# A change to a kernel

A Trainium2 kernel in raw Bass. Each change is traced through the code before it is run; then its result is given, and at the end why.

## The inputs

From the reference program:

~~~python
D_MODEL = 2048
BATCH = 1
SEQ = 1024
DEPTH = 1
DEC_BATCH = 8
DEC_SEQ = 1
PAST_LEN = 1024
PAGE_SIZE = 128
N_META = 16
POOL_WINDOWS = (2, 4, 8, 16)
N_POOL_GROUPS = len(POOL_WINDOWS)
POOL_W = D_MODEL // 2
POOL_GROUP = POOL_W // N_POOL_GROUPS
POOL_PAD = max(POOL_WINDOWS) - 1
ATTN_W = D_MODEL // 2
HEAD_DIM = 128
N_HEADS = ATTN_W // HEAD_DIM
N_KV_HEADS = 2
GQA_GROUP = N_HEADS // N_KV_HEADS
N_IDX_HEADS = 16
IDX_DIM = 64
TOPK_MAX = 256
Q_BLOCK = 128
D_MIX = POOL_W + ATTN_W
SPLIT_WIDTHS = (POOL_W, POOL_W, N_HEADS * HEAD_DIM, N_KV_HEADS * HEAD_DIM, N_KV_HEADS * HEAD_DIM,
                ATTN_W, N_IDX_HEADS * IDX_DIM, IDX_DIM, N_IDX_HEADS)
D_IN_PROJ = sum(SPLIT_WIDTHS)
RMS_EPS = 1e-6
kernel_name = 'hymba_pool_dsa_alibi_step'
_drawn_inputs = setup_inputs
def setup_inputs(seed: int = 0) -> dict:
    key = jax.random.key(seed)
    ks = jax.random.split(key, 14)
    n_pages = PAST_LEN // PAGE_SIZE
    n_used = DEC_BATCH * n_pages
    n_phys = n_used + max(1, n_used // 4)
    nrm = jax.random.normal
    page_table = jax.random.permutation(ks[0], n_phys)[:n_used].reshape(DEC_BATCH, n_pages).astype(jnp.int32)
    return {
        'x_prompt': nrm(ks[1], (BATCH, SEQ, D_MODEL), jnp.float32),
        'x_sample': nrm(ks[2], (DEC_BATCH, DEC_SEQ, D_MODEL), jnp.float32),
        'cache_k': nrm(ks[3], (DEPTH, n_phys, PAGE_SIZE, N_KV_HEADS, HEAD_DIM), jnp.float32),
        'cache_v': nrm(ks[4], (DEPTH, n_phys, PAGE_SIZE, N_KV_HEADS, HEAD_DIM), jnp.float32),
        'cache_idx_k': nrm(ks[5], (DEPTH, n_phys, PAGE_SIZE, IDX_DIM), jnp.float32),
        'state_pool': nrm(ks[6], (DEPTH, DEC_BATCH, POOL_PAD, POOL_W), jnp.float32),
        'page_table': page_table,
        'meta_tokens': nrm(ks[7], (N_META, D_MODEL), jnp.float32),
        'norm_g': 1.0 + 0.1 * nrm(ks[8], (DEPTH, D_MODEL), jnp.float32),
        'w_in': nrm(ks[9], (DEPTH, D_MODEL, D_IN_PROJ), jnp.float32) * D_MODEL ** -0.5,
        'w_pool': nrm(ks[10], (DEPTH, N_POOL_GROUPS, POOL_GROUP, POOL_GROUP), jnp.float32) * POOL_GROUP ** -0.5,
        'pool_scale': 1.0 + 0.1 * nrm(ks[11], (DEPTH, POOL_W), jnp.float32),
        'w_out': nrm(ks[12], (DEPTH, D_MIX, D_MODEL), jnp.float32) * D_MIX ** -0.5,
        'final_norm_g': 1.0 + 0.1 * nrm(ks[13], (D_MODEL,), jnp.float32),
    }
def setup_inputs(seed=0):
    import zlib
    import numpy as np
    out = dict(_drawn_inputs(seed))
    spreads = {}
    factors = {}
    for name, (base, spread) in spreads.items():
        noise = np.random.default_rng([zlib.crc32(name.encode()), seed]).standard_normal(out[name].shape)
        drawn = base * np.exp(spread * noise) if base else spread * noise
        out[name] = jnp.asarray(drawn.astype(out[name].dtype))
    for name, factor in factors.items():
        out[name] = (out[name] * factor).astype(out[name].dtype)
    return out
~~~

## The kernel

This version passes the check below. Parts that the changes do not touch are left out, as marked.

~~~python
from contextlib import ExitStack
import concourse.bass as bass
import numpy as np
from concourse import mybir
F32 = mybir.dt.float32
F32R = mybir.dt.float32r
I32 = mybir.dt.int32
ALU = mybir.AluOpType
ACT = mybir.ActivationFunctionType
AX = mybir.AxisListType
D = 2048
META, SEQ, NSAMP = 16, 1024, 8
# ... lines 13 to 17 left out
HEADS, KVH, HD = 8, 2, 128
IH, ID = 16, 64
PAST, PAGE, NPAGES = 1024, 128, 8
# ... lines 21 to 23 left out
C_U, C_ZP, C_Q, C_K, C_V, C_ZA, C_QI, C_KI, C_WI = np.cumsum(
    [0, POOLW, POOLW, HEADS * HD, KVH * HD, KVH * HD, HEADS * HD, IH * ID, ID]).tolist()
# ... lines 26 to 34 left out
BANK = 512
# ... lines 36 to 39 left out
NPROB = 3
# ... lines 41 to 49 left out
def banks(width):
    return [(c, min(BANK, width - c)) for c in range(0, width, BANK)]
# ... lines 52 to 54 left out
def constants():
# ... lines 56 to 61 left out
    c[32:40, K_TQ + NTILE - 1] = -PAST
# ... lines 63 to 72 left out
def build(nc, io):
# ... lines 74 to 87 left out
    with ExitStack() as top:
        def sem(name):
            return top.enter_context(nc.semaphore(name))
        def sb(name, shape, dt=F32, ctx=top):
            return ctx.enter_context(nc.sbuf_tensor(name, shape, dt))
        ps = top.enter_context(nc.psum_tensor("ps", [128, 8, BANK], F32))
        psf = ps[:, :, :].rearrange("p b c -> p (b c)")
        cst = sb("cst", [128, K_S])
        ident = cst[:, K_ID:K_ID + 128]
        pages = sb("pages", [1, NSAMP * NPAGES], I32)
        with ExitStack() as c1:
            wslot = sb("wslot", [128, 4, NPAGES, KVH * HD], F32, c1)
        wraw = sb("wraw", [128, 4, HALF, 128])
        whi = sb("whi", [128, 2, HALF, 128], F32R)
        wlo = sb("wlo", [128, 2, HALF, 128], F32R)
        with ExitStack() as c1:
            akh = sb("akh", [128, KVH, L], F32R, c1)
            akl = sb("akl", [128, KVH, L], F32R, c1)
            kvtok = sb("kvtok", [128, NTILE, 2 * KVH * HD], F32, c1)
# ... lines 107 to 112 stand in the diff
            slot = sb("slot", [128, 2, NPAGES, KVH * HD], F32, c1)
            with ExitStack() as c2:
                prob = sb("prob", [128, NPROB, 4, L], F32, c2)
# ... lines 116 to 126 stand in the diff
        with ExitStack() as c1:
            late = sb("late", [128, 2 * KT, T], F32, c1)
        ahi = sb("ahi", [128, KT, T], F32R)
        alo = sb("alo", [128, KT, T], F32R)
        with ExitStack() as c1:
            xt = sb("xt", [128, 3, D], F32, c1)
# ... lines 133 to 138 left out
        with ExitStack() as c1:
            with ExitStack() as c2:
                fh6 = sb("fh6", [128, 6, D], F32, c2)
            with ExitStack() as c2:
                orow = sb("orow", [128, 4, T], F32, c2)
            with ExitStack() as c2:
                under = sb("under", [128, 6 * D], F32, c2)
                fst = sb("fst", [128, 10, NTILE], F32, c2)
        score = sb("score", [128, sum(keys_of(i) for i in TOPK_TILES)])
        m8 = sb("m8", [128, len(TOPK_TILES), 8])
        with ExitStack() as c1:
# ... lines 150 to 153 left out
            with ExitStack() as c2:
                rsc = sb("rsc", [128, PAST + 1], F32, c2)
                ikt = sb("ikt", [128, PAST + 1], F32, c2)
            khi = sb("khi", [128, L], F32R, c1)
            klo = sb("klo", [128, L], F32R, c1)
            with ExitStack() as c2:
                qst = sb("qst", [128, 2, IH // 2, 128], F32R, c2)
                qraw = sb("qraw", [128, IH // 2, 128], F32, c2)
                relub = sb("relub", [128, L], F32, c2)
            with ExitStack() as c2:
                qbd = sb("qbd", [128, 4, 128], F32, c2)
                iload1 = sb("iload1", [128, NPAGES, 2, ID], F32, c2)
                beside = sb("beside", [128, 4, 128], F32, c2)
                iload0 = sb("iload0", [128, NPAGES, 2, ID], F32, c2)
        with ExitStack() as c1:
# ... lines 169 to 171 left out
            pw = sb("pw", [128, 2, GROUP], F32, c1)
            pu = sb("pu", [128, 2, T], F32, c1)
            pt = sb("pt", [128, 2, T], F32, c1)
            with ExitStack() as c2:
                pz = sb("pz", [128, 2, T], F32, c2)
            ulast = sb("ulast", [128, POOLW // 128, PAD + NSAMP], F32, c1)
# ... lines 178 to 183 stand in the diff
            osb = sb("osb", [128, 2, 4, 128], F32, c1)
            knew = sb("knew", [128, KVH, NSAMP], F32, c1)
            qsamp = sb("qsamp", [128, HEADS, NSAMP], F32, c1)
            zsamp = sb("zsamp", [128, HEADS, NSAMP], F32, c1)
            ast = sb("ast", [128, 3, NPROB, 4], F32, c1)
            sst64 = sb("sst64", [64, 3], F32, c1)
            osamp = sb("osamp", [128, HEADS, NSAMP], F32, c1)
            vtail = sb("vtail", [128, KVH, T - 128 * (NTILE - 1)], F32, c1)
            with ExitStack() as c2:
                kin = sb("kin", [128, KVH, T], F32, c2)
            with ExitStack() as c2:
                vnew = sb("vnew", [1, NSAMP * KVH * HD], F32, c2)
        dead = late[:, :, 0:BANK]
# ... lines 197 to 203 left out
        S = {}
        for name in ("cst_in", "g_in", "x_in0", "x_in1", "x_in2", "x_sq", "x_rms", "x_sqrt", "x_scaled", "x_scaled_rest",
                     "x_turned", "a_hi", "a_lo", "w_in0", "w_in1", "w_in2", "w_in3", "w_hi", "w_lo", "w_used",
                     "evac", "stored0", "stored1", "small", "pages_in", "state_in", "ul_in", "ul_turned", "ul_kept", "ul_out", "st_summed", "st_kept", "psg_kept",
                     "p_in", "p_mixed", "p_mm", "p_scaled", "p_gated", "p_stored", "pool_step",
                     "spos_in", "kin_in", "vin_in", "aq_in0", "aq_in1", "az_in0", "az_in1",
                     "kvtok_kept0", "kvtok_kept1", "kv_out", "kv_turned", "gated", "o_stored0", "o_stored1",
                     "pv_mm", "vnew_in", "sv_used", "so_copied", "so_turned", "ck_in0", "ck_in1", "cv_in0", "cv_in1", "cv0_in4",
                     "cv0_in5", "cv0_in6", "cv0_in7", "cv1_in4", "cv1_in5", "cv1_in6", "cv1_in7",
                     "sgated", "os_stored", "o_in0", "o_in1", "o_in2", "o_in3", "o_hi", "o_lo",
# ... lines 214 to 220 stand in the diff
                     "ik0_in0", "ik0_in1", "ik1_in0", "ik1_in1", "ik_turned", "ik_copied", "qb_ready", "slogits", "srelu", "ssum", "ssum_kept",
                     "wcol_in", "ikn_in", "maxed", "taken", "outs"):
            S[name] = sem(name)
        block = top.enter_context(nc.Block())
        B_MAIN = 1 + NQI
        B_OUT = B_MAIN + NMAIN
# ... lines 227 to 247 left out
        def load_block(q, n, src, width=128, i=None, guard=True):
            for s in range(2):
                load_half(q, n, s, src, width, 0 if i is None else i, guard)
        def split_hi(act, n, s, width=128, i=None, first=False):
            p = pair(n)
            add1, add4 = (0, 0) if i is None else (i, 4 * i)
# ... lines 254 to 257 left out
            nc.scalar.activation(hi[:, s, :, 0:width], wraw[:, 2 * p + s, :, 0:width],
                                 ACT.Copy).then_inc(S["w_hi"], 1)
        def split_lo(dve, n, s, width=128, i=None):
            p = pair(n)
            add = 0 if i is None else 4 * i
            dve.wait_ge(S["w_hi"], 2 * n + s + 1 + add)
            hi, lo = (whi, wlo) if n else (khi0, klo0)
            nc.vector.tensor_tensor(lo[:, s, :, 0:width], wraw[:, 2 * p + s, :, 0:width],
                                    hi[:, s, :, 0:width].bitcast(F32), ALU.subtract).then_inc(S["w_lo"], 1)
        def project(pe, n, width=128, i=None, first=False):
            add2, add4 = (0, 0) if i is None else (2 * i, 4 * i)
# ... lines 269 to 277 left out
        def step(n, a, width=128, chunks=None):
            s, k = divmod(a, HALF)
            hi, lo = (whi, wlo) if n else (khi0, klo0)
            for w, parts in ((hi, (ahi, alo)), (lo, (ahi,))):
                for m in parts:
                    for c in range(len(chunks_of(n))) if chunks is None else chunks:
                        t0, tn = chunks_of(n)[c]
                        last = nc.tensor.matmul(ps[0:width, 3 * pair(n) + c, 0:tn], w[:, s, k, 0:width],
                                                m[:, a, t0:t0 + tn],
                                                start=(a == 0 and w is hi and m is ahi),
                                                stop=(a == KT - 1 and w is lo))
# ... lines 289 to 338 left out
        def step_dve(dve, n, a):
            if weights_at(n, a) is not None:
                split_lo(dve, n + 1, weights_at(n, a))
        def logit_column(u, w):
            return 1536 if u % 2 == 0 else 3072 - (w - 2 * BANK if w > 2 * BANK else 0)
        def relu_of(u):
            return relua if u % 2 == 0 else relub
        def load_index_keys(q, j, half):
# ... lines 347 to 352 left out
            first = half * NPAGES // 2
            for b in range(2):
                for k, page in enumerate(page_ids(q, 2 * j + b, first, NPAGES // 2)):
# ... lines 356 to 360 left out
        def final_rows(t):
            if t < 6:
                return fh6[:, t, :].rearrange("p (s c) -> p s c", c=BANK)
# ... lines 364 to 370 left out
        def load_pages(q, src, dst, b, half, arrived):
            first = half * NPAGES // 2
            for k, page in enumerate(page_ids(q, b, first, NPAGES // 2)):
                q.dma_start(dst[:, first + k, :], src[0, bass.ds(page, 1), :, :, :].rearrange("o s d e -> (o s) (d e)")
                            ).then_inc(S[arrived], 16)
        def load_keys(q, b, half):
            if b == 6:
                q.wait_ge(S["p_turned"], blocks_to(len(AUNITS)))
                q.wait_ge(S[f"ck_in{half}"], 8 * 6 * NPAGES)
            load_pages(q, ck, key_slot(b), b, half, f"ck_in{half}")
        def load_values(q, b, half):
            if b >= 4:
                q.wait_ge(S["sk_turned"], KVH * (b + 1))
# ... lines 384 to 389 left out
        def evacuate(act, n, width=128, i=None, func=None, first=False, stored=True, scale=1.0):
            p = parity(n)
            add1, add4 = (0, 0) if i is None else (i, 4 * i)
# ... lines 393 to 395 left out
            f = func or ACT.Copy
# ... lines 397 to 405 left out
        def store_block(act, n, dst, width=128, i=None):
            p = parity(n)
            add2 = 0 if i is None else 2 * i
# ... lines 409 to 411 left out
        ATILES = [8, 7, 6, 5, 4, 3, 2, 1, 0]
        AUNITS = [(i, g) for i in ATILES for g in range(KVH)]
        NHEAD = 4 * len(AUNITS)
        LAG = 7
        def back_blocks(k):
            if k < LAG or k >= NHEAD + LAG:
                return []
            v, r = divmod(k - LAG, 4)
            return [(v, j) for j in quarter(AUNITS[v][0], r)]
        def qbuf(u):
            return (u // KVH) % 2
# ... lines 423 to 429 stand in the diff
            return 7 if u % 2 == 0 else 2
        def blocks_to(u):
            return sum(i + 1 for i, _ in AUNITS[:u])
        def dist_of(i):
            if i in SOFF:
                return score_of(i)
            return dist01[:, 128 * (i * (i + 1) // 2):128 * (i * (i + 1) // 2) + keys_of(i)]
        def page_ids(q, b, first=0, count=NPAGES):
            at = b * NPAGES + first
# ... lines 439 to 442 left out
        def _(sp):
# ... lines 444 to 488 left out
            for what, *x in indexer_order():
                if what == "head" and x[0] % (IH // 2) == 0 and x[0] // (IH // 2) + 1 < len(QUNITS):
                    load_query(x[0] // (IH // 2) + 1)
                if what == "step" and weights_at(*x) is not None and x[0] + 2 < B_MAIN + NX:
# ... lines 493 to 496 left out
            def load_new_keys(j):
                if j:
                    sp.wait_ge(S["slogits"], j)
                with nc.allow_non_contiguous_dma(reason="one new key"):
                    for b in range(2):
                        sp.dma_start(ikt[64 * b:64 * b + 64, PAST:PAST + 1],
# ... lines 503 to 571 left out
            for u, (i, g) in enumerate(AUNITS):
# ... lines 573 to 583 left out
                if u == len(AUNITS) - 2:
                    sp.wait_ge(S["p_turned"], blocks_to(len(AUNITS)))
# ... lines 586 to 600 left out
            for k in range(4, KT):
                if k == POOLW // 128:
# ... lines 603 to 607 left out
                    for p in range(2):
                        sp.wait_ge(S[f"o_stored{p}"], 16 * len(AUNITS[p::2]))
# ... lines 610 to 647 left out
        def _(act):
            def turned_hi(i):
                for q in range(4):
                    act.wait_ge(S["x_turned"], 4 * i + q + 1)
                    c = cols_of(i)
                    nc.scalar.activation(ahi[:, 4 * q:4 * q + 4, 128 * i:128 * i + c],
                                         ps[:, TBANKS[q], :].rearrange("p (k t) -> p k t", k=4)[:, :, 0:c],
                                         ACT.Copy).then_inc(S["a_hi"], 1)
# ... lines 656 to 685 left out
            nc.scalar.activation(khi[:, :], relub[:, :], ACT.Copy).then_inc(S["ki_hi"], 1)
            def query_hi(n):
# ... lines 688 to 692 left out
                nc.scalar.activation(qst[:, n % 2, :, 0:c], qraw[:, :, 0:c], ACT.Copy).then_inc(S["q_hi"], 1)
            query_hi(0)
            act.wait_ge(S["ki_lo"], 1)
            for what, *x in indexer_order():
# ... lines 697 to 709 left out
                nc.scalar.activation(relu_of(u)[0:rows, 0:w], psf[0:rows, o:o + w], ACT.Relu).then_inc(S["relu_done"], 1)
            for what, *x in samples_order():
                if what == "step":
                    step_act(act, *x)
                if what == "turn":
# ... lines 715 to 718 left out
                    nc.scalar.activation(ikt[:, 0:PAST], psf[:, 3072:3072 + PAST], ACT.Copy).then_inc(S["ik_copied"], 1)
# ... lines 720 to 733 left out
            nc.scalar.activation(ulrow[:, :], psf[0:PAD + NSAMP, 3072:4096], ACT.Copy).then_inc(S["ul_kept"], 1)
            act.wait_ge(S["st_summed"], 1)
            nc.scalar.activation(sst[:, :, :], psf[:, 3072:3072 + 64].rearrange("p (c b) -> p c b", b=NSAMP),
                                 ACT.Copy).then_inc(S["st_kept"], 1)
# ... lines 738 to 740 left out
            def pool_group(g, i2, func, first=False, heads=None):
                for q in range(4):
# ... lines 743 to 748 left out
                    if q == 0:
# ... lines 750 to 753 left out
                        nc.scalar.activation(psg[:, :], psc[:, bass.ds(g * 2, 2)], ACT.Copy).then_inc(S["psg_kept"], 1)
# ... lines 755 to 768 left out
            pool_group(0, 0, ACT.Copy, first=True, heads=0)
            with act.Fori(1, 2) as g:
                pool_group(g, g * 2, ACT.Copy, heads=4)
            with act.Fori(2, groups - 1) as g:
                pool_group(g, g * 2, ACT.Copy)
# ... lines 774 to 806 left out
            nc.scalar.activation(akh[:, :, :], kin[:, :, 0:L], ACT.Copy).then_inc(S["ak_hi"], 1)
            def query_parts(s):
# ... lines 809 to 812 left out
                nc.scalar.activation(qh[:, s % 2, :, 0:c], qin[:, s % 2, :, 0:c], ACT.Copy).then_inc(S["aq_hi"], 1)
            query_parts(0)
            nc.scalar.activation(knew[:, :, :], kin[:, :, L:T], ACT.Copy).then_inc(S["knew_kept"], 1)
            for i in range(0, NTILE, 2):
                n = cols_of(i)
                act.wait_ge(S["kv_turned"], i + 1)
                nc.scalar.activation(kvtok[0:n, i, :], ps[0:n, i % 6, :], ACT.Copy).then_inc(S["kvtok_kept0"], 1)
            t = 0
            for k in range(NHEAD + LAG):
                for v, j in back_blocks(k):
                    i = AUNITS[v][0]
                    act.wait_ge(S["p_turned"], t + 1)
# ... lines 825 to 828 left out
                    nc.scalar.activation(pts[0:kn, t % 2, 0:w], ps[0:kn, 5 + t % 2, 0:w], ACT.Copy
# ... lines 830 to 833 left out
                if 1 <= k <= NHEAD:
                    u, r = divmod(k - 1, 4)
                    n, w = rows_of(AUNITS[u][0]), keys_of(AUNITS[u][0])
                    act.wait_ge(S["amax"], k)
                    x = prob[0:n, u % NPROB, r, 0:w]
                    h = 4 * AUNITS[u][1] + r
                    nc.scalar.activation(x, x, ACT.Exp, bias=ast[0:n, 0, u % NPROB, r:r + 1], scale=slope(h),
                                         accum_out=ast[0:n, 1, u % NPROB, r:r + 1]).then_inc(S["aexp"], 1)
                if k % 2 and 3 <= k < NHEAD + 2:
                    u, r = divmod(k - 2, 4)
                    n, w = rows_of(AUNITS[u][0]), keys_of(AUNITS[u][0])
                    act.wait_ge(S["inverse"], (k - 1) // 2)
                    x = prob[0:n, u % NPROB, r, 0:w]
                    nc.scalar.activation(x, x, ACT.Copy, scale=ast[0:n, 2, u % NPROB, r:r + 1]).then_inc(S["normed1"], 1)
            def operand_hi(k):
                act.wait_ge(S[f"o_in{k % 4}"], 16 * (k // 4 + 1))
                nc.scalar.activation(ohi[:, k, :], orow[:, k % 4, :], ACT.Copy).then_inc(S["o_hi"], 1)
            for m in range(NSAMP * KVH):
                b, g = divmod(m, KVH)
                act.wait_ge(S["sk_turned"], m + 1)
                if m == 0:
# ... lines 855 to 862 stand in the diff
                if m in (8, 10, 12, 14):
                    operand_hi((m - 8) // 2)
            act.wait_ge(S["smax"], 1)
            nc.scalar.activation(sprob[:, :], sprob[:, :], ACT.Exp, bias=sst64[:, 0:1],
                                 scale=cst[0:64, K_SLOPE:K_SLOPE + 1],
                                 accum_out=sst64[:, 1:2]).then_inc(S["sexp"], 1)
            for s in range(2):
                split_hi(act, B_OUT, s)
            act.wait_ge(S["sp_turned"], 1)
            nc.scalar.activation(spt[:, 0:NPAGES, :], ps[:, 3, :].rearrange("p (j r) -> p j r", r=64), ACT.Copy)
            nc.scalar.activation(spt[0:1, NPAGES, :], ps[0:1, 4, 0:64], ACT.Copy).then_inc(S["spt_copied"], 1)
            for j in range(NSAMP // 2):
                act.wait_ge(S["sv_used"], 2 * j + 2)
                nc.scalar.activation(sout[:, j, :], ps[0:HEADS, SAMPLE_BANKS[j], :], ACT.Copy).then_inc(S["so_copied"], 1)
# ... lines 877 to 879 left out
            def out_evacuate(u):
# ... lines 881 to 887 left out
                nc.scalar.activation(to, banks_, ACT.Copy).then_inc(S["evac"], 1)
# ... lines 889 to 936 left out
            nc.scalar.activation(x, x, ACT.Copy, scale=fst[:, 9, t:t + 1]).then_inc(S["f_act"], 1)
# ... lines 938 to 941 left out
        def _(dve):
            tick = [0]
            def chain(ins):
                tick[0] += 1
                ins.then_inc(S["small"], 1)
                dve.wait_ge(S["small"], tick[0])
            dve.wait_ge(S["cst_in"], 16)
            def turned_lo(i):
                for q in range(4):
# ... lines 951 to 953 left out
                    nc.vector.tensor_tensor(alo[:, 4 * q:4 * q + 4, out],
                                            ps[:, TBANKS[q], :].rearrange("p (k t) -> p k t", k=4)[:, :, 0:c],
                                            ahi[:, 4 * q:4 * q + 4, out].bitcast(F32),
                                            ALU.subtract).then_inc(S["a_lo"], 1)
# ... lines 958 to 995 left out
            nc.vector.tensor_tensor(klo[:, :], relub[:, :], khi[:, :].bitcast(F32),
                                    ALU.subtract).then_inc(S["ki_lo"], 1)
            def query_lo(n):
# ... lines 999 to 1003 left out
                nc.vector.tensor_tensor(qst[64:128, n % 2, :, 0:c], qraw[64:128, :, 0:c],
                                        qst[64:128, n % 2, :, 0:c].bitcast(F32), ALU.subtract).then_inc(S["q_lo"], 1)
            query_lo(0)
            dve.wait_ge(S["score_init"], 1)
            for what, *x in indexer_order():
# ... lines 1009 to 1021 left out
                nc.vector.scalar_tensor_tensor(out=out, in0=relu_of(u)[0:rows, 0:keys_of(i)],
                                               scalar=wsc[0:rows, i, 8 * h + k:8 * h + k + 1], in1=out,
                                               op0=ALU.mult, op1=ALU.add).then_inc(S["scored"], 1)
# ... lines 1025 to 1068 left out
            chain(nc.vector.memset(last8[32:40, PAST + 1:L], NEG_MASK))
# ... lines 1070 to 1087 left out
            for t in TOPK_TILES:
                n = 128 if t < NTILE - 1 else 40
                x = score_of(t)[0:n, :]
                chain(nc.vector.tensor_scalar(x, x, (NEG_TAKEN + NEG_MASK) / 2, NEG_BIAS, ALU.is_gt, ALU.mult))
                chain(nc.vector.scalar_tensor_tensor(out=x, in0=x, scalar=cst[0:n, K_TQ + t:K_TQ + t + 1],
                                                     in1=spos[0:n, 0:keys_of(t)], op0=ALU.add, op1=ALU.add))
            for t in range(FIRST_TOPK):
                nc.vector.tensor_scalar(dist_of(t), spos[:, 0:keys_of(t)], cst[:, K_TQ + t:K_TQ + t + 1], None,
                                        ALU.add).then_inc(S["dist_made"], 1)
            dve.wait_ge(S["ak_hi"], 1)
            nc.vector.tensor_tensor(akl[:, :, :], kin[:, :, 0:L], akh[:, :, :].bitcast(F32),
                                    ALU.subtract).then_inc(S["ak_lo"], 1)
            def query_rest(s):
                dve.wait_ge(S["aq_hi"], s + 1)
                c = cols_of(ATILES[s])
                nc.vector.tensor_tensor(ql[:, s % 2, :, 0:c], qin[:, s % 2, :, 0:c],
                                        qh[:, s % 2, :, 0:c].bitcast(F32), ALU.subtract).then_inc(S["aq_lo"], 1)
# ... lines 1105 to 1111 left out
            dve.wait_ge(S["dist_masked"], FIRST_TOPK)
            def normalize(u, r):
                i, g = AUNITS[u]
                n, w = rows_of(i), keys_of(i)
                dve.wait_ge(S["aexp"], 4 * u + r + 1)
                inverse = nc.vector.reciprocal(ast[0:n, 2, u % NPROB, r:r + 1], ast[0:n, 1, u % NPROB, r:r + 1])
                if r % 2:
                    inverse.then_inc(S["inverse"], 1)
                    return
                chain(inverse)
                x = prob[0:n, u % NPROB, r, 0:w]
                nc.vector.tensor_scalar(x, x, ast[0:n, 2, u % NPROB, r:r + 1], None, ALU.mult).then_inc(S["normed0"], 1)
            def gate(u):
                i, g = AUNITS[u]
                n = rows_of(i)
                if g == 0:
                    dve.wait_ge(S[f"az_in{qbuf(u)}"], 16 * (u // KVH // 2 + 1))
                if u == 0:
                    nc.vector.tensor_copy(zsamp[:, :, :], zin[:, 0, :, TAIL:TAIL + NSAMP])
                dve.wait_ge(S["pv_mm"], blocks_to(u + 1))
                if u >= 2:
                    dve.wait_ge(S[f"o_stored{u % 2}"], 16 * (u // 2))
                nc.vector.tensor_tensor(osb[:, u % 2, :, 0:n],
                                        ps[:, out_bank(u), 0:4 * n].rearrange("p (h t) -> p h t", h=4),
                                        zin[:, qbuf(u), 4 * g:4 * g + 4, 0:n], ALU.mult).then_inc(S["gated"], 1)
            for k in range(NHEAD):
                u, r = divmod(k, 4)
                i, g = AUNITS[u]
                n, w = rows_of(i), keys_of(i)
                dve.wait_ge(S["aqk"], k + 1)
                if u >= NPROB and r == 0:
                    dve.wait_ge(S["p_turned"], blocks_to(u - NPROB + 1))
# ... lines 1144 to 1146 left out
                nc.vector.tensor_tensor_reduce(x, dist_of(i)[0:n, :], psf[0:n, o:o + w], 1.0, NEG_TAKEN, ALU.add,
                                               ALU.max, peak).then_inc(S["abias"], 1)
                dve.wait_ge(S["abias"], k + 1)
                nc.vector.tensor_scalar(peak, peak, -slope(4 * g + r), None, ALU.mult).then_inc(S["amax"], 1)
                if k >= 2:
                    normalize(*divmod(k - 2, 4))
                if g == KVH - 1 and r == 2 and u // KVH + 1 < NTILE:
                    query_rest(u // KVH + 1)
                if r == 0 and u >= 3:
                    gate(u - 3)
            normalize(len(AUNITS) - 1, 2)
            normalize(len(AUNITS) - 1, 3)
            gate(len(AUNITS) - 3)
            gate(len(AUNITS) - 2)
            dve.wait_ge(S["p_turned"], blocks_to(len(AUNITS)))
            chain(nc.vector.memset(qz[:, :, :], 0.0))
            for m in range(NSAMP * KVH):
                b, g = divmod(m, KVH)
# ... lines 1165 to 1181 stand in the diff
                                           ).then_inc(S["smax"], 1)
            dve.wait_ge(S["sexp"], 1)
            chain(nc.vector.reciprocal(sst64[:, 2:3], sst64[:, 1:2]))
            nc.vector.tensor_scalar(sprob[:, :], sprob[:, :], sst64[:, 2:3], None, ALU.mult).then_inc(S["snormed"], 1)
            for s in range(2):
                split_lo(dve, B_OUT, s)
            dve.wait_ge(S["so_turned"], NSAMP // 2)
            for g in range(KVH):
                heads = slice(4 * g, 4 * g + 4)
                turned = ps[:, 6, 0:KVH * HEADS * NSAMP].rearrange("p (b x) -> p b x", b=NSAMP)
                last = nc.vector.tensor_tensor(osamp[:, heads, :].rearrange("p h b -> p b h"),
                                               turned[:, :, HEADS * g + 4 * g:HEADS * g + 4 * g + 4],
                                               zsamp[:, heads, :].rearrange("p h b -> p b h"), ALU.mult)
            last.then_inc(S["sgated"], 1)
            for k in range(4, KT):
                operand_lo(k)
            chain(nc.vector.memset(fst[:, :, :], 0.0))
            def add_residual(u):
                c, n = divmod(u, NOUT)
                dve.wait_ge(S["h_turned"], u + 1)
                if c == 0:
# ... lines 1203 to 1205 left out
                    nc.vector.tensor_tensor(h, psf[:, 3072:3840].rearrange("p (t d) -> p t d", d=128), h, ALU.add
# ... lines 1207 to 1211 left out
                nc.vector.tensor_tensor(dead[:, a:a + 8:4, at], ps[:, bank, 0:256].rearrange("p (t d) -> p t d", d=128),
                                        x[:, 0:2, :], ALU.add)
                r = cols_of(NTILE - 1)
                nc.vector.tensor_tensor(dead[0:r, a + 8, at], ps[0:r, bank, 256:384], x[0:r, 2, :], ALU.add
                                        ).then_inc(S["h_added"], 1)
            def moments(c):
# ... lines 1218 to 1220 left out
                nc.vector.tensor_tensor(col[4], col[0], col[1], ALU.add)
                chain(nc.vector.tensor_tensor(col[5], col[2], col[3], ALU.add))
                chain(nc.vector.tensor_tensor(col[4], col[4], col[5], ALU.add))
                chain(nc.vector.tensor_scalar(col[5], col[4], 1.0 / D, EPS, ALU.mult, ALU.add))
                nc.vector.reciprocal(col[6], col[5]).then_inc(S["f_rms"], 1)
                dve.wait_ge(S["f_sqrt"], c + 1)
                chain(nc.vector.tensor_tensor(col[8], col[7], col[7], ALU.mult))
                chain(nc.vector.tensor_tensor(col[8], col[8], col[5], ALU.mult))
                chain(nc.vector.tensor_scalar(col[8], col[8], -0.5, 1.5, ALU.mult, ALU.add))
# ... lines 1230 to 1233 left out
                else:
                    chain(last)
# ... lines 1236 to 1269 left out
        def _(pe):
# ... lines 1271 to 1344 left out
            for what, *x in samples_order():
                if what == "step":
                    step_among(pe, *x)
                if what == "turn":
                    j = x[0]
                    for half in range(2):
                        pe.wait_ge(S[f"ik{half}_in{j % 2}"], 16 * NPAGES * (j // 2 + 1))
# ... lines 1352 to 1433 left out
            def scores(k):
                u, r = divmod(k, 4)
                i, g = AUNITS[u]
# ... lines 1437 to 1439 left out
                if k >= 2:
                    pe.wait_ge(S["abias"], k - 1)
                o = score_bank(k, w)
                pieces = banks(w) if o % BANK == 0 else [(BANK * b + w % BANK, BANK) for b in range(w // BANK)]
                rest = [x for x in pieces if x[1] < BANK] if w > 2 * BANK else []
                if o % BANK:
                    rest = [(0, w % BANK)]
                for part in ([x for x in pieces if x not in rest], rest):
                    if part is rest and rest and k:
                        pe.wait_ge(S["abias"], k)
                    for q, m in ((qh, akh), (qh, akl), (ql, akh)):
                        for c, cw in part:
                            last = nc.tensor.matmul(psf[0:n, o + c:o + c + cw], q[:, qbuf(u), 4 * g + r, 0:n],
                                                    m[:, g, c:c + cw], start=m is akh and q is qh, stop=q is ql)
                last.then_inc(S["aqk"], 1)
            def weighted(t, v, j):
                i, g = AUNITS[v]
# ... lines 1457 to 1461 left out
                if j == 0 and v == 1:
                    pe.wait_ge(S["abias"], 4 * KVH)
# ... lines 1464 to 1466 left out
            for k in range(NHEAD + LAG):
# ... lines 1468 to 1472 left out
                for v, j in back_blocks(k):
                    i, g = AUNITS[v]
                    n = rows_of(i)
                    kn = min(128, L - 128 * j)
                    if j == 0:
                        pe.wait_ge(S["normed0"], 2 * v + 2)
                        pe.wait_ge(S["normed1"], 2 * v + 2)
# ... lines 1480 to 1484 left out
                    last.then_inc(S["p_turned"], 1)
# ... lines 1486 to 1491 left out
            pe.wait_ge(S["abias"], NHEAD)
            pe.wait_ge(S["pt_copied"], blocks_to(len(AUNITS)))
            for m in range(NSAMP * KVH + 1):
                if m < NSAMP * KVH:
                    b, g = divmod(m, KVH)
                    if g == 0 and b in (0, 6):
                        for half in range(2):
                            pe.wait_ge(S[f"ck_in{half}"], 8 * NPAGES * (6 if b == 0 else NSAMP))
                    if m == 1:
                        pe.wait_ge(S["gated"], len(AUNITS))
                        for c, w in banks(PAST + 1):
                            last = nc.tensor.matmul(psf[0:64, c:c + w], cst[32:40, K_ESEL:K_ESEL + 64],
# ... lines 1504 to 1527 stand in the diff
            nc.tensor.transpose(ps[0:1, 4, 0:64], sprob[:, PAST:PAST + 1], ident[0:64, 0:64]).then_inc(S["sp_turned"], 1)
            pe.wait_ge(S["spt_copied"], 1)
            pe.wait_ge(S["vnew_in"], 16)
            def turn_samples(j):
                pe.wait_ge(S["so_copied"], j + 1)
                for x in range(2 * KVH):
                    o = HEADS * (2 * KVH * j + x)
                    last = nc.tensor.transpose(ps[:, 6, o:o + HEADS], sout[:, j, 128 * x:128 * x + 128],
                                               ident[0:HEADS, 0:HEADS])
                last.then_inc(S["so_turned"], 1)
            for b in range(NSAMP):
                for half in range(2):
                    if b == 0:
                        pe.wait_ge(S[f"cv_in{half}"], 16 * 4 * NPAGES // 2)
                    if b >= 4:
                        pe.wait_ge(S[f"cv{half}_in{b}"], 16 * NPAGES // 2)
                o = HEADS * b
                for k in range(NPAGES):
                    nc.tensor.matmul(sample_out(b), spt[:, k, o:o + HEADS],
                                     value_slot(b)[:, k, :], start=k == 0, stop=False)
                nc.tensor.matmul(sample_out(b), spt[0:1, NPAGES, o:o + HEADS], vnew[0:1, 256 * b:256 * b + 256],
# ... lines 1549 to 1552 left out
            def turn_h(u):
# ... lines 1554 to 1560 left out
                for t in tiles:
                    c = cols_of(t)
                    o = 128 * (t - tiles[0])
                    last = nc.tensor.transpose(psf[0:c, BANK * bank + o:BANK * bank + o + 128],
                                               stage[:, parity(n), o:o + c], ident)
                last.then_inc(S["h_turned"], 1)
            for u in range(UNITS):
                n = B_OUT + u
                pe.wait_ge(S["evac"], before(n) + 1)
                for s in range(2):
# ... lines 1571 to 1573 left out
                    for k in range(HALF):
# ... lines 1575 to 1577 left out
                        for w, x in ((whi, 0), (whi, 1), (wlo, 0)):
                            for c, (t0, tn) in enumerate(OUT_CHUNKS[u // NOUT]):
                                last = nc.tensor.matmul(ps[:, 3 * pair(n) + c, 0:tn], w[:, s, k, :],
                                                        oparts[:, a, x, t0:t0 + tn],
                                                        start=a == 0 and w is whi and x == 0,
                                                        stop=a == KT - 1 and w is wlo)
# ... lines 1584 to 1586 left out
        def _(pool):
            tick = [0]
            def chain(ins):
                tick[0] += 1
                ins.then_inc(S["pool_step"], 1)
                pool.wait_ge(S["pool_step"], tick[0])
            for i in range(NTILE):
# ... lines 1594 to 1599 left out
                chain(nc.gpsimd.tensor_scalar(x, x, nst[0:n, 5, i:i + 1], None, ALU.mult))
# ... lines 1601 to 1645 left out
            for t in range(FIRST_TOPK):
                pool.wait_ge(S["dist_made"], FIRST_TOPK)
                nc.gpsimd.affine_select(out=dist_of(t), in_=dist_of(t), compare_op=ALU.is_ge, fill=NEG_BIAS,
                                        base=128 * t, pattern=[[-1, keys_of(t)]], channel_multiplier=1
                                        ).then_inc(S["dist_masked"], 1)
# ... lines 1651 to 1654 left out
            pool.wait_ge(S["p_turned"], blocks_to(len(AUNITS)))
# ... lines 1656 to 1684 left out
~~~

## The check

Each version is built for the chip and then run in the instruction-level simulator with its race detector on. The run must end, and the outputs must be finite and agree with the reference within bounds. A version can fail by a data race, a semaphore race, a deadlock, NaN or inf, wrong values, a read of memory that it has not written, or a refusal by the build. The simulator fills memory that was never written with NaN and refuses most reads of bytes that still belong to an earlier tile. The race detector takes semaphore waits and drains, with what follows from them, as order. Queue order serves between TensorE's matmuls and transposes, except in the row-tile case below; on another engine it does not order a compute instruction's write after an earlier compute instruction's read, whatever the distance. It also counts as data races, when nothing orders them, two engines on one PSUM bank and 32-partition quadrant, reads included; two matmuls from different row tiles of one tiling mode into one bank and quadrant; and two Pool instructions in which different Q7 cores both read or both write the same 16 partitions, the cores being counted from each operand's start partition. A wait on an engine's compute instruction covers its earlier compute instructions. Most reads of SBUF or PSUM bytes last written under another tensor's name are refused, padding included.

## Change 1, to the kernel above

~~~diff
--- before.py
+++ after.py
@@ -107,6 +107,10 @@
             pts = sb("pts", [128, 2, BANK], F32, c1)
             with ExitStack() as c2:
                 vslot = sb("vslot", [128, 3, NPAGES, KVH * HD], F32, c2)
+            with ExitStack() as c2:
+                spt = sb("spt", [128, NPAGES + 1, 64], F32, c2)
+                sout = sb("sout", [HEADS, 4, BANK], F32, c2)
+                qz = sb("qz", [128, NSAMP * KVH, 64], F32, c2)
             qin = sb("qin", [128, 2, HEADS, 128], F32, c1)
             qh = sb("qh", [128, 2, HEADS, 128], F32R, c1)
             ql = sb("ql", [128, 2, HEADS, 128], F32R, c1)
@@ -116,11 +120,10 @@
             with ExitStack() as c2:
                 slot67 = sb("slot67", [128, 2, NPAGES, KVH * HD], F32, c2)
                 vslot3 = sb("vslot3", [128, NPAGES, KVH * HD], F32, c2)
-                skt = sb("skt", [128, 2, PAST], F32, c2)
-                qz = sb("qz", [128, NSAMP * KVH, 64], F32, c2)
-                sbias = sb("sbias", [64, PAST + 1], F32, c2)
-                sprob = sb("sprob", [64, PAST + 1], F32, c2)
-                spt = sb("spt", [128, NPAGES + 1, 64], F32, c2)
+                skh = sb("skh", [128, 2, PAST], F32R, c2)
+                skl = sb("skl", [128, 2, PAST], F32R, c2)
+                qzh = sb("qzh", [128, NSAMP * KVH, 64], F32R, c2)
+                qzl = sb("qzl", [128, NSAMP * KVH, 64], F32R, c2)
         with ExitStack() as c1:
             oparts = sb("oparts", [128, KT, 2, T], F32R, c1)
             ohi, olo = oparts[:, :, 0, :], oparts[:, :, 1, :]
@@ -178,6 +181,8 @@
             ulrow = sb("ulrow", [PAD + NSAMP, POOLW], F32, c1)
             strow = sb("strow", [NSAMP * PAD, POOLW], F32, c1)
         with ExitStack() as c1:
+            with ExitStack() as c2:
+                sprob = sb("sprob", [64, PAST + 1], F32, c2)
             spos = sb("spos", [128, L], F32, c1)
             dist01 = sb("dist01", [128, 3 * 128], F32, c1)
             zin = sb("zin", [128, 2, HEADS, 128], F32, c1)
@@ -214,7 +219,7 @@
                      "xb_in0", "xb_in1", "h_added", "h_turned", "squared", "fx_in",
                      "fg_in", "hg_made", "f_scale", "f_act", "f_rms", "f_sqrt", "f_done", "y_out0", "y_out1",
                      "ak_hi", "ak_lo", "knew_kept", "aqk", "aq_hi", "aq_lo", "p_turned", "pt_copied", "amax", "aexp",
-                     "abias", "normed0", "normed1", "inverse", "dist_made", "dist_masked", "sk_turned", "sk_copied", "sqk", "smax", "sexp",
+                     "abias", "normed0", "normed1", "inverse", "dist_made", "dist_masked", "sk_turned", "sk_hi", "sk_lo", "qz_hi", "qz_lo", "sqk", "smax", "sexp",
                      "sp_turned", "spt_copied", "qz_made", "sdist", "sbias_made", "snormed",
                      "kiw_turned", "kiw_kept", "kiraw_in", "ki_hi", "ki_lo", "q_in", "q_hi", "q_lo",
                      "logits", "relu_done", "scored", "score_init",
@@ -423,7 +428,6 @@
         def score_bank(k, w):
             return 0 if k % 2 == 0 else 1536 - (w - 2 * BANK if w > 2 * BANK else 0)
         SAMPLE_BANKS = (0, 1, 2, 5)
-        sout = skt[0:HEADS, :, :].rearrange("p a (j c) -> p (a j) c", c=BANK)
         def sample_out(b):
             return ps[0:HEADS, SAMPLE_BANKS[b // 2], 256 * (b % 2):256 * (b % 2) + 256]
         def out_bank(u):
@@ -855,8 +859,11 @@
                     act.wait_ge(S["p_turned"], blocks_to(len(AUNITS)))
                 if m >= 2:
                     act.wait_ge(S["sqk"], m - 1)
-                nc.scalar.activation(skt[:, m % 2, :], psf[:, 2048 + 1024 * (m % 2):3072 + 1024 * (m % 2)],
-                                     ACT.Copy).then_inc(S["sk_copied"], 1)
+                nc.scalar.activation(skh[:, m % 2, :], psf[:, 2048 + 1024 * (m % 2):3072 + 1024 * (m % 2)],
+                                     ACT.Copy).then_inc(S["sk_hi"], 1)
+                if m == 0:
+                    act.wait_ge(S["qz_made"], 1)
+                    nc.scalar.activation(qzh[:, :, :], qz[:, :, :], ACT.Copy).then_inc(S["qz_hi"], 1)
                 if m == 8:
                     act.wait_ge(S["kv_out"], 16 * 6)
                     act.wait_ge(S["vnew_in"], 16)
@@ -1165,17 +1172,29 @@
                 x = nc.vector.tensor_copy(qz[:, m, 8 * b + 4 * g:8 * b + 4 * g + 4], qsamp[:, 4 * g:4 * g + 4, b])
             x.then_inc(S["qz_made"], 1)
             gate(len(AUNITS) - 1)
+            def key_lo(m):
+                dve.wait_ge(S["sk_hi"], m + 1)
+                if m >= 2:
+                    dve.wait_ge(S["sqk"], m - 1)
+                nc.vector.tensor_tensor(skl[:, m % 2, :], psf[:, 2048 + 1024 * (m % 2):3072 + 1024 * (m % 2)],
+                                        skh[:, m % 2, :].bitcast(F32), ALU.subtract).then_inc(S["sk_lo"], 1)
+            dve.wait_ge(S["qz_hi"], 1)
+            nc.vector.tensor_tensor(qzl[:, :, :], qz[:, :, :], qzh[:, :, :].bitcast(F32),
+                                    ALU.subtract).then_inc(S["qz_lo"], 1)
+            key_lo(0)
             dve.wait_ge(S["sdist"], 1)
-            nc.vector.tensor_copy(sbias[:, :], psf[0:64, 0:PAST + 1]).then_inc(S["sbias_made"], 1)
+            nc.vector.tensor_copy(sprob[:, :], psf[0:64, 0:PAST + 1]).then_inc(S["sbias_made"], 1)
             def operand_lo(k):
                 dve.wait_ge(S["o_hi"], k + 1)
                 nc.vector.tensor_tensor(olo[:, k, :], orow[:, k % 4, :], ohi[:, k, :].bitcast(F32),
                                         ALU.subtract).then_inc(S["o_lo"], 1)
-            for k in range(4):
-                operand_lo(k)
+            for m in range(1, NSAMP * KVH):
+                key_lo(m)
+                if m in (9, 11, 13, 15):
+                    operand_lo((m - 9) // 2)
             dve.wait_ge(S["sqk"], NSAMP * KVH)
             dve.wait_ge(S["sbias_made"], 1)
-            chain(nc.vector.tensor_tensor(sprob[:, :], psf[0:64, 0:PAST + 1], sbias[:, :], ALU.add))
+            chain(nc.vector.tensor_tensor(sprob[:, :], psf[0:64, 0:PAST + 1], sprob[:, :], ALU.add))
             chain(nc.vector.tensor_reduce(sst64[:, 0:1], sprob[:, :], AX.X, ALU.max))
             nc.vector.scalar_tensor_tensor(out=sst64[:, 0:1], in0=sst64[:, 0:1], scalar=-1.0,
                                            in1=cst[0:64, K_SLOPE:K_SLOPE + 1], op0=ALU.mult, op1=ALU.mult
@@ -1504,24 +1523,25 @@
                                                     score_of(NTILE - 1)[32:40, c:c + w], start=True, stop=True)
                         last.then_inc(S["sdist"], 1)
                     if m >= 2:
-                        pe.wait_ge(S["sk_copied"], m - 1)
+                        pe.wait_ge(S["sk_lo"], m - 1)
                     for k in range(NPAGES):
                         o = 2048 + 1024 * (m % 2) + 128 * k
                         last = nc.tensor.transpose(psf[:, o:o + 128], key_slot(b)[:, k, 128 * g:128 * g + 128], ident)
                     last.then_inc(S["sk_turned"], 1)
                 if m == 1:
-                    pe.wait_ge(S["qz_made"], 1)
+                    pe.wait_ge(S["qz_lo"], 1)
                     pe.wait_ge(S["sbias_made"], 1)
                     pe.wait_ge(S["knew_kept"], 1)
                 if m:
                     b, g = divmod(m - 1, KVH)
-                    pe.wait_ge(S["sk_copied"], m)
-                    q = qz[:, m - 1, :]
-                    for c, w in banks(PAST):
-                        nc.tensor.matmul(psf[0:64, c:c + w], q, skt[:, (m - 1) % 2, c:c + w], start=m == 1,
-                                         stop=m == NSAMP * KVH)
-                    nc.tensor.matmul(psf[0:64, PAST:PAST + 1], q, knew[:, g, b:b + 1], start=m == 1,
-                                     stop=m == NSAMP * KVH).then_inc(S["sqk"], 1)
+                    first, end = m == 1, m == NSAMP * KVH
+                    nc.tensor.matmul(psf[0:64, PAST:PAST + 1], qz[:, m - 1, :], knew[:, g, b:b + 1], start=first, stop=end)
+                    for q, keys, ready in ((qzh, skh, "sk_hi"), (qzl, skh, "sk_hi"), (qzh, skl, "sk_lo")):
+                        pe.wait_ge(S[ready], m)
+                        for c, w in banks(PAST):
+                            last = nc.tensor.matmul(psf[0:64, c:c + w], q[:, m - 1, :], keys[:, (m - 1) % 2, c:c + w],
+                                                    start=first and q is qzh and keys is skh, stop=end and keys is skl)
+                    last.then_inc(S["sqk"], 1)
             pe.wait_ge(S["snormed"], 1)
             for k in range(NPAGES):
                 nc.tensor.transpose(ps[:, 3, 64 * k:64 * k + 64], sprob[:, 128 * k:128 * k + 128], ident[0:64, 0:64])
~~~

### Trace

1. Hunks in order.
   - Allocation, first hunk: `spt`, `sout`, `qz` go into a new `c2` scope after the one holding `vslot` and before `qin`.
   - Allocation, second hunk: `skt`, `qz`, `sbias`, `sprob`, `spt` leave the scope over `prob`; `skh`, `skl`, `qzh`, `qzl` (F32R) enter.
   - Third: `sprob` goes into a scope ahead of `spos`.
   - Names: `sk_copied` is replaced by `sk_hi`, `sk_lo`, `qz_hi`, `qz_lo`.
   - The `sout` view of `skt` is removed.
   - ScalarE: writes `skh`, and at m=0 `qzh`.
   - VectorE: new `key_lo`, `qzl`; the bias copy goes to `sprob`; `operand_lo(0..3)` is interleaved.
   - TensorE: waits on `sk_lo` and `qz_lo`; three F32R products plus one fp32 new-key column in banks 0-2.

2. Sizes over `prob`. `prob` holds 3·4·1040·4 = 49920 bytes per partition. The new scope holds slot67 16384 + vslot3 8192 + skh 8192 + skl 8192 + qzh 4096 + qzl 4096 = 49152. It stays inside the old peak, so space closes there.

3. `sprob` over `spos`: 1025·4 = 4100 bytes against L·4 = 4160. Is `spos` still read when `sprob` is first written? The printed reads are the chained `scalar_tensor_tensor` over `TOPK_TILES` and the `dist_of(t)` adds, which increment `dist_made`. Pool waits `dist_made` at FIRST_TOPK, and VectorE then has `dve.wait_ge(S["dist_masked"], FIRST_TOPK)`. The copy into `sprob` is far later and writes all [64, 1025] elements before the exp or the add reads them. Closed.

4. Key splitting at m=0. TensorE transposes into columns 2048-3071 (banks 4, 5) and raises `sk_turned`. ScalarE reads them into `skh` and raises `sk_hi` to 1. `key_lo(0)` waits `sk_hi` >= 1, so the two readers do not meet in a bank. At m=1 the banks are 6, 7. At m=2 TensorE waits `sk_lo` >= 1, which is the end of both reads of banks 4, 5. At m=15 it waits `sk_lo` >= 14, the reads of m=13. While ScalarE reads m+1, VectorE reads m, always the other pair. No collision.

5. Reuse of `skh`/`skl`. ScalarE at m=2 waits `sqk` >= 1, raised by the last product of key 0, and the TensorE increment covers its earlier matmuls. `key_lo(2)` waits `sqk` >= 1 too. At m=15 both wait for 14, key 13. Closed. The operands are legal: F32R outputs in SBUF, one PSUM input with an SBUF input on VectorE.

6. Is there a cycle? ScalarE at m=0 waits `qz_made`, raised by VectorE before the last `gate`. VectorE waits `qz_hi`, then does `qzl` and `key_lo(0)`, then waits `sdist`. TensorE raises `sdist` at m=1 after `gated`, before its waits on `qz_lo` and `sbias_made`. VectorE meets both. At m=9 `operand_lo(0)` needs `o_hi` >= 1, which ScalarE issues at m=8. At m=15 it needs 4, issued at m=14. No cycle in the printed lines.

7. Accumulation. The column at 1024 is bank 2, separate from banks 0 and 1. Its matmul has start only for m=1. In banks 0 and 1 start occurs only for `qzh`·`skh` at m=1; the other products accumulate. The start follows `sbias_made`, so the distance values have been copied out. `hi·hi + lo·hi + hi·lo` is the intended split. Values close here.

8. The first hunk's addresses. The `vslot` scope ends before the new scope opens, and the new one ends before `qin`; all three therefore begin at the same byte, X. `vslot` spans 3·8·256·4 = 24576 bytes. `qin`, `qh` and `ql` take 8192 each, also 24576. The new names take: spt 9·64·4 = 2304, at X..X+2304; sout 4·512·4 = 8192, at X+2304..X+10496; qz 16·64·4 = 4096, at X+10496..X+14592. So `spt` and most of `sout` lie in `vslot[:, 0]`, and `qz` lies in `vslot[:, 1]` (X+8192..X+16384). The question is whether `vslot` is live at the same time.

9. Who uses `vslot`? The body of `value_slot` is left out. The allocations count as follows: keys have wslot 4 + slot 2 + slot67 2 = 8 samples. Values 4-7 wait `sk_turned` >= KVH·(b+1), so they replace keys already turned. Values 0-3 need four places: `vslot` 3 and `vslot3` 1. TensorE confirms that the four are resident together: `if b == 0: pe.wait_ge(S[f"cv_in{half}"], 16 * 4 * NPAGES // 2)` waits for all four at once, and no later wait exists for b=1..3.

10. Liveness. `spt` is read by every value matmul, `spt[:, k, o:o + HEADS]` against `value_slot(b)[:, k, :]`. ScalarE writes it after `sp_turned` and raises `spt_copied`. With the address of `vslot[:, 0]`, either the load destroys `spt` or `spt` destroys page 0, 1 and part of 2 of sample 0's values (1024 bytes per page). No order saves both.

11. `qz` is met sooner. VectorE writes it with `chain(nc.vector.memset(qz[:, :, :], 0.0))` after `p_turned` reaches `blocks_to(len(AUNITS))`. Against the old reader of those bytes, `qh`, this is ordered, since all scores precede the last turned blocks. Against the DMA into `vslot[:, 1]`, neither the memset nor the `qz` copies wait on `cv_in0` or `cv_in1`; only TensorE's much later PV loop shows such a wait. In the other direction, `load_values` was written for a `qz` held in other memory, and a printed wait of a loader on `qz_made`, `qz_hi` or `qz_lo` does not exist. The call sites of loads 0-2 are left out, and so is the end of `load_values` (384-389).

12. What that gives. If the load and the memset are unordered, two writes hit X+10496..X+14592: a data race at whichever comes second. If an unseen wait orders them, ScalarE's read of `qz`, or the PV read of `value_slot(0)` after `spt` was written, meets bytes last written under another name. The Trainium skill's DMA page says a DMA's data is ordered only by its completion semaphore, so the missing `cv_in` wait counts.

13. `sout` over `vslot[:, 0]` and `[:, 1]`: at j=0 ScalarE waits `sv_used` >= 2, samples 0 and 1 done, and writes X+2304..X+4352, inside sample 0's slot. Up to j=3 it reaches X+10496, in sample 1's slot, used by then. This one closes by itself.

14. Weighing. The split, banks, semaphore counts and sizes hold. The shared bytes of `spt`/`qz` and `vslot` are a fault on every schedule; the first meeting is the `qz` writes beside the value loads, with no wait between them. A data race is forecast first, with the stale-owner read as the alternative if hidden load waits order the writes.

Verdict before the run: it fails with a data race (chance of passing: 6 in 100).

### Result

The version failed with a data race.

~~~text
RaceCondition: Single-core race (core 0)
WRITE(vslot) without proper synchronization with prior op READ(qz) which is DVE instruction #1184, but this WRITE is only synchronized with DVE instructions through #1165. The current op is SDMA packets on HWDGE queue of SP (qSPDynamicHW) engines 0,1,2,3,4,5,6,7,8,9,10,11,12,13,14,15 (#279 on engine 0).
Prior Instruction I-5571 : DVE TensorTensor wait:S[qz_hi]>=1 out=[dt.float32r@qzl_set:[[1024, 128], [1, 1024]]] in=[dt.float32@qz_set:[[1024, 128], [1, 1024]], dt.float32@qzh_set:[[1024, 128], [1, 1024]]] op=AluOpType.subtract  update:S[qz_lo]++1
Current Instruction I-1394 :  SP DMACopy out=[dt.float32@vslot_set+2560:[[6144, 128], [1, 256]], R64[SP_bcreg0_lo:SP_bcreg0_hi]] in=[dt.float32@cache_v_set:R[SP_tmp_1392][[256, 128], [1, 256]], R64[SP_bcreg0_lo:SP_bcreg0_hi]] queue=qSPDynamicHW mode=Copy oob_is_err=True cce_op=AluOpType.bypass single_packet=False ant_dge_precooked=True  update:S[cv_in0]+=16
~~~

## Trying a fix

Steps 8, 11 and 14 found it: SP's `cv_in0` load writes `vslot_set+2560`, sample 1's page 2, inside `qz`. DVE #1184 reads `qz` for `qzl`, but the load covers DVE only through #1165. Step 10 shows that waits cannot suffice: `spt` and the values need disjoint bytes.

~~~diff
--- before.py
+++ after.py
@@ -108,8 +108,4 @@
             with ExitStack() as c2:
                 vslot = sb("vslot", [128, 3, NPAGES, KVH * HD], F32, c2)
-            with ExitStack() as c2:
-                spt = sb("spt", [128, NPAGES + 1, 64], F32, c2)
-                sout = sb("sout", [HEADS, 4, BANK], F32, c2)
-                qz = sb("qz", [128, NSAMP * KVH, 64], F32, c2)
             qin = sb("qin", [128, 2, HEADS, 128], F32, c1)
             qh = sb("qh", [128, 2, HEADS, 128], F32R, c1)
@@ -121,8 +117,13 @@
                 slot67 = sb("slot67", [128, 2, NPAGES, KVH * HD], F32, c2)
                 vslot3 = sb("vslot3", [128, NPAGES, KVH * HD], F32, c2)
+                with ExitStack() as c3:
+                    sout = sb("sout", [HEADS, 4, BANK], F32, c3)
                 skh = sb("skh", [128, 2, PAST], F32R, c2)
                 skl = sb("skl", [128, 2, PAST], F32R, c2)
+                with ExitStack() as c3:
+                    spt = sb("spt", [128, NPAGES + 1, 64], F32, c3)
                 qzh = sb("qzh", [128, NSAMP * KVH, 64], F32R, c2)
                 qzl = sb("qzl", [128, NSAMP * KVH, 64], F32R, c2)
+                qz = sb("qz", [128, NSAMP * KVH, 64], F32, c2)
         with ExitStack() as c1:
             oparts = sb("oparts", [128, KT, 2, T], F32R, c1)
~~~

`sout` takes `skh`'s bytes and `spt` those of `qzh`; both are written only after the last score product. `qz` raises the scope to 53248 bytes, ending 133376 from the start of `akh`. `ahi` and `alo` already cover 134144 there, so the scope reaches no tensor behind them, and `p_turned` orders `qz` after projection. The main risk is a hidden early load over `sprob` in its new place beside `fh6`, or an unseen wait missing before later operands. Chance of passing: 77 in 100.

The patched version passed the check.

The pass confirms that the separate places for `qz`, `spt` and `sout` cure the fault. No wait was added and the key split is kept; only the change's placement over `vslot` is given up. The three moves were not tested singly, and the patched version was not run on a chip. The cause puts the load "inside `qz`": its bytes are 10240 to 11264, and `qz` starts at 10496. "sample 1's page 2" rests on the left-out `value_slot`. `sprob` does not lie "beside `fh6`": by the printed allocations it lies over bytes that `fh6` covers too.

## Why change 1 failed

The race rule decides: a DMA's write to bytes that VectorE reads earlier needs a path of waits from that read to the issue of the DMA. Before the change `qz` lay in the scope over `prob`, off `vslot`'s bytes.

A chip could be harmed. The bytes are the same. By the Trainium skill's DMA page the DMA engines wait on no semaphore, and any wait is made by the issuing sequencer before dispatch. No wait carries the `qzl` read to SP's load, so cached values can land in `qz` before `qzl` or the new-key matmuls read it.

The trace in hindsight. The forecast was right, by the true cause. Steps 8 and 11 decided it: the 10496-byte offset and the missing order between the value loads and `qz`.

Step 14's "the first meeting is the `qz` writes" does not match the report, which pairs a read of `qz` with the later DMA write. Step 12 spoke of "two writes"; those are likely unordered too, but the message does not name them. Step 12 also put the weight on a missing `cv_in` wait, while the order that the message misses is the other one, from the VectorE read to the load that SP issues.

The result settles step 11's doubt: the loader waits did not reach the `qzl` read. Steps 9, 10 and 13 rested on the left-out `value_slot`. Step 10's fault, `spt` over `vslot[:, 0]`, was in the version but is not what the message reports, so the failing run does not test it; the patched version does not have it, since `spt` now lies over `qzh`.

To carry over. When a buffer moves into a scope that reuses another's bytes, compute its offset and check every DMA still to land in the old owner, in both directions, for a semaphore path to each access of the new one. Where both must hold data at once, give them separate bytes.
